# A change to a kernel

A Trainium2 kernel in Tile. Each change is traced through the code before it is run; then its result is given, and at the end why.

## The inputs

From the reference program:

~~~python
D_MODEL = 1024
BATCH = 1
SEQ = 2048
DEPTH = 1
DEC_BATCH = 8
DEC_SEQ = 16
PAST_LEN = 512
CHUNK = 64
Q_BLOCK = 128
EPS = 1e-6
D_SSD = 512
SSD_HEAD_DIM = 64
N_SSD_HEADS = D_SSD // SSD_HEAD_DIM
N_SSD_GROUPS = 2
SSD_HEADS_PER_GROUP = N_SSD_HEADS // N_SSD_GROUPS
D_STATE = 128
SSD_CONV_W = 4
SSD_CONV_DIM = D_SSD + 2 * N_SSD_GROUPS * D_STATE
D_FOX = 512
FOX_HEAD_DIM = 64
N_FOX_HEADS = D_FOX // FOX_HEAD_DIM
FOX_SCALE = FOX_HEAD_DIM ** -0.5
D_MIX = D_SSD + D_FOX
IN_COLS = D_SSD + SSD_CONV_DIM + N_SSD_HEADS + 3 * D_FOX + N_FOX_HEADS
D_FF = 2816
FFN_CONV_W = 3
kernel_name = 'hymba_ssd_fox_convffn_stream_step'
_drawn_inputs = setup_inputs
def setup_inputs(seed: int = 0) -> dict:
    key = jax.random.key(seed)
    ks = jax.random.split(key, 24)
    f32 = jnp.float32
    nrm = lambda k, shape, s=1.0: jax.random.normal(k, shape, f32) * s
    dt0 = jnp.exp(jax.random.uniform(ks[12], (DEPTH, N_SSD_HEADS), f32) * (math.log(0.1) - math.log(0.001)) + math.log(0.001))
    return {
        'x_prompt': nrm(ks[0], (BATCH, SEQ, D_MODEL)),
        'x_sample': nrm(ks[1], (DEC_BATCH, DEC_SEQ, D_MODEL)),
        'cache_fox_k': nrm(ks[2], (DEPTH, DEC_BATCH, PAST_LEN, N_FOX_HEADS, FOX_HEAD_DIM)),
        'cache_fox_v': nrm(ks[3], (DEPTH, DEC_BATCH, PAST_LEN, N_FOX_HEADS, FOX_HEAD_DIM)),
        'cache_fox_logf': jax.nn.log_sigmoid(nrm(ks[4], (DEPTH, DEC_BATCH, PAST_LEN, N_FOX_HEADS)) + 3.0),
        'state_ssd': nrm(ks[5], (DEPTH, DEC_BATCH, N_SSD_HEADS, SSD_HEAD_DIM, D_STATE), 0.5),
        'state_ssd_conv': nrm(ks[6], (DEPTH, DEC_BATCH, SSD_CONV_W - 1, SSD_CONV_DIM)),
        'state_ffn_conv': nrm(ks[7], (DEPTH, DEC_BATCH, FFN_CONV_W - 1, 2 * D_FF)),
        'norm1_g': 1.0 + nrm(ks[8], (DEPTH, D_MODEL), 0.02),
        'w_in': nrm(ks[9], (DEPTH, D_MODEL, IN_COLS), D_MODEL ** -0.5),
        'ssd_conv_w': nrm(ks[10], (DEPTH, SSD_CONV_W, SSD_CONV_DIM), SSD_CONV_W ** -0.5),
        'ssd_conv_b': nrm(ks[11], (DEPTH, SSD_CONV_DIM), 0.02),
        'ssd_dt_bias': dt0 + jnp.log(-jnp.expm1(-dt0)),
        'ssd_a_log': jnp.log(jax.random.uniform(ks[13], (DEPTH, N_SSD_HEADS), f32, 1.0, 16.0)),
        'ssd_d': 1.0 + nrm(ks[14], (DEPTH, N_SSD_HEADS), 0.1),
        'ssd_norm_g': 1.0 + nrm(ks[15], (DEPTH, D_SSD), 0.02),
        'fox_f_bias': jax.random.uniform(ks[16], (DEPTH, N_FOX_HEADS), f32, 1.0, 5.0),
        'w_out': nrm(ks[17], (DEPTH, D_MIX, D_MODEL), D_MIX ** -0.5),
        'norm2_g': 1.0 + nrm(ks[18], (DEPTH, D_MODEL), 0.02),
        'w_up': nrm(ks[19], (DEPTH, D_MODEL, 2 * D_FF), D_MODEL ** -0.5),
        'ffn_conv_w': nrm(ks[20], (DEPTH, FFN_CONV_W, 2 * D_FF), FFN_CONV_W ** -0.5),
        'ffn_conv_b': nrm(ks[21], (DEPTH, 2 * D_FF), 0.02),
        'w_down': nrm(ks[22], (DEPTH, D_FF, D_MODEL), D_FF ** -0.5),
        'final_norm_g': 1.0 + nrm(ks[23], (D_MODEL,), 0.02),
    }
def setup_inputs(seed=0):
    import zlib
    import numpy as np
    out = dict(_drawn_inputs(seed))
    spreads = {}
    factors = {'cache_fox_logf': 8.203,
     'ssd_norm_g': 3.718,
     'norm2_g': 2.874,
     'ffn_conv_b': 4.457,
     'final_norm_g': 8.437}
    for name, (base, spread) in spreads.items():
        noise = np.random.default_rng([zlib.crc32(name.encode()), seed]).standard_normal(out[name].shape)
        drawn = base * np.exp(spread * noise) if base else spread * noise
        out[name] = __import__('jax').numpy.asarray(drawn.astype(out[name].dtype))
    for name, factor in factors.items():
        out[name] = (out[name] * factor).astype(out[name].dtype)
    return out
~~~

## The kernel

This version passes the check below. Parts that the changes do not touch are left out, as marked.

~~~python
from contextlib import ExitStack
import concourse.bass as bass
import concourse.tile as tile
from concourse import mybir
from concourse.masks import make_identity
from concourse._compat import with_exitstack
F32 = mybir.dt.float32
F32R = mybir.dt.float32r
BF16 = mybir.dt.bfloat16
AF = mybir.ActivationFunctionType
ALU = mybir.AluOpType
AX = mybir.AxisListType
PSUM = bass.MemoryType.PSUM
DRAM = bass.MemoryType.DRAM
P = 128
D = 1024
KT = D // P
SEQ = 2048
NB = 8
# ... lines 20 to 22 left out
NTILE = TOK // P
SMP = NTILE - 1
# ... lines 25 to 27 left out
NFF = FF // P
# ... lines 29 to 31 left out
PAD1 = 4
PAD2 = 2
NPART = 4
# ... lines 35 to 40 left out
KB = 4
DQ = "sass"
YB = 9
WB = 6
XB = 1
QB = 4
PB = 5
WA = 3
# ... lines 49 to 54 left out
def hybrid_step(ctx: ExitStack, tc: tile.TileContext, i: dict, o: dict):
    nc = tc.nc
    V, S, G, T = nc.vector, nc.scalar, nc.gpsimd, nc.tensor
    dma, dW, dS, dA = ({"s": nc.sync, "a": nc.scalar, "g": nc.gpsimd}[x].dma_start for x in DQ)
    ctx.enter_context(nc.allow_non_contiguous_dma(reason="small layout moves"))
    dram = ctx.enter_context(tc.tile_pool(name="dram", bufs=1, space=DRAM))
# ... lines 61 to 67 left out
    mix_d = dram.tile([NTILE, P, KT, P], F32, name="mix_d")
# ... lines 69 to 72 left out
    const = ctx.enter_context(tc.tile_pool(name="const", bufs=1))
    ident = const.tile([P, P], F32, name="ident")
# ... lines 75 to 78 left out
    cb = B.enter_context(tc.tile_pool(name="cb", bufs=1, side="right"))
    ones = cb.tile([P, P], F32, name="ones")
    V.memset(ones, 1.0)
    g1c = cb.tile([P, KT], F32, name="g1c")
    nc.scalar.dma_start(g1c, i["g1c"])
    def split(src, hi, lo, heng, leng):
        if heng is S:
            S.copy(hi, src)
        else:
            heng.tensor_copy(hi, src)
        leng.tensor_sub(lo, src, hi.bitcast(F32))
    def split2(src, hi, lo, leng):
        S.copy(hi, src)
        m = src.shape[1] // 2
        for c in (slice(0, m), slice(m, 2 * m)):
            leng.tensor_sub(lo[:, c], src[:, c], hi[:, c].bitcast(F32))
    def rsq(ss, n):
        G.tensor_scalar(ss, ss, 1.0 / n, EPS, op0=ALU.mult, op1=ALU.add)
        G.tensor_tensor(ss, ss, mhalf[:, 0:ss.shape[1]], op=ALU.pow)
# ... lines 98 to 108 left out
    psb = B.enter_context(tc.tile_pool(name="psb", bufs=1, space=PSUM, side="right"))
    ap_ = A.enter_context(tc.tile_pool(name="a", bufs=1, reuse_waits="tile"))
    psa = A.enter_context(tc.tile_pool(name="psa", bufs=1, space=PSUM, reuse_waits="tile"))
    def at(shape, tag, bufs, dt=F32):
        return ap_.tile(shape, dt, tag=tag, name=tag, bufs=bufs)
# ... lines 114 to 117 left out
    def bt_(shape, tag, bufs, dt=F32):
        return bp.tile(shape, dt, tag=tag, name=tag, bufs=bufs)
# ... lines 120 to 125 left out
    def a_head(p):
        first = p == 0
        prev = wins_of[p - 1][-1] if p else None
        wins_of[p] = []
        todo = []
        for e, w in enumerate(part_windows(p)):
            todo.append((e, w, w[0] // P, 2, PAD1, i["xTw"][w[0] // 256]))
            if w[2]:
                todo.append((e, w, SMP, 1, PAD1 + w[1] - w[0], i["xTs"]))
        def load(e, w, c0, n, col, xsrc):
            xTs = []
            for kk in range(0, KT, 4):
                xT = at([P, 4, 256], "qk" if first and e and n == 2 else "xT", 2)
                dma(xT[:, :, :n * P], xsrc[:, kk:kk + 4])
                xTs.append(xT)
            return xTs
        def sizes_by_columns(n, xTs):
            sq = at([P, 2, 4, 256], "cmw", WA)
            for kk in range(2):
                S.activation(sq[:, kk, :, :n * P], xTs[kk][:, :, :n * P], AF.Square)
            pz = tpt()
            for c in range(n):
                for k in range(KT):
                    T.matmul(pz[:, c:c + 1], sq[:, k // 4, k % 4, c * P:(c + 1) * P], ones[:, 0:1], start=k == 0, stop=k == KT - 1)
            ss = at([P, 2], "ss", 4)
# ... lines 151 to 170 stand in the diff
            N = n * P
            if col == PAD1:
                W = win_width(w, PAD1)
                wt = at([P, 2, KT, W], f"nT{e}", 1, F32R)
                if not e and first:
                    V.memset(wt[:, :, :, 0:PAD1].bitcast(F32), 0.0)
                else:
                    pw, pt = wins_of[p][0] if e else prev
                    ed = PAD1 + pw[1] - pw[0]
                    V.tensor_copy(wt[:, :, :, 0:PAD1], pt[:, :, :, ed - PAD1:ed].bitcast(F32))
                wins_of[p].append((w, wt))
            wt = wins_of[p][e][1]
            pr = tpt()
            for c in range(n):
                T.matmul(pr[:, c * P:(c + 1) * P], ones, dgs[c], start=True, stop=True)
            for kk in range(0, KT, 4):
                xT = xTs[kk // 4]
                for k in range(4):
# ... lines 189 to 209 stand in the diff
        xTs = load(*todo[1])
        dgs = diagonals(ss[2:4])
        yield
        yield from rows(*todo[1], xTs, dgs)
        yield
    def gates(p, dtf):
        n = 5 if p == 0 else 4
        cs = [SMP] if p == 0 else []
        t = at([P, 5, 16], "g_t", 1)
        u = at([P, 5, 16], "g_u", 1)
        s = at([P, 5, 16], "g_s", 1)
        z = at([P, 5, 16], "g_z", 1)
        ac = at([P, 5, 16], "g_a", 1)
        t, u, s, z, ac = (x[:, :n] for x in (t, u, s, z, ac))
        V.tensor_add(t, dtf[:, :n], b16[:, None, :].to_broadcast([P, n, 16]))
# ... lines 225 to 230 stand in the diff
        V.tensor_mul(z, s, s)
# ... lines 232 to 237 stand in the diff
        ld = at([P, 5, 16], "g_ld", 1)[:, :n]
        V.tensor_mul(ld[:, :, 0:8], t[:, :, 0:8], abc[:, None, :].to_broadcast([P, n, 8]))
        V.tensor_scalar_mul(ld[:, :, 8:16], t[:, :, 8:16], -1.0)
        lf = at([P, 5, 8], "g_lf", 1)[:, :n]
        V.tensor_copy(lf, ld[:, :, 8:16])
# ... lines 243 to 248 stand in the diff
        T.matmul(pc[:, 128:192], ones, ld[:, 0:4].rearrange("p c x -> p (c x)"), start=True, stop=True)
        if p == 0:
            T.matmul(pc[:, 64:80], btri, ld[:, 4], start=True, stop=True)
            T.matmul(pc[:, 192:208], blk2, ld[:, 4], start=True, stop=True)
        ct = at([P, 2, 5, 16], "g_ct", 1)[:, :, :n]
        V.tensor_copy(ct, pc[:, 0:256].rearrange("p (a c x) -> p a c x", a=2, x=16)[:, :, :n])
        tp_ = at([P, 5, 8], "g_tp", 1)[:, :n]
        V.tensor_sub(tp_, ct[:, 1, :, 0:8], ct[:, 0, :, 0:8])
        regs = [(slice(0, 4), slice(4 * p, 4 * p + 4))] + ([(slice(4, 5), slice(SMP, SMP + 1))] if p == 0 else [])
        for a, b in regs:
            V.tensor_copy(dt_t[:, b], t[:, a, 0:8])
            V.tensor_copy(acs[:, b], ct[:, 0, a, 0:8])
# ... lines 261 to 266 stand in the diff
        pr = tpt()
        T.transpose(pr[0:8 * n, 0:P], an[:, 0:8 * n], ident)
        ar = at([40, P], "g_ar", 1)
        V.tensor_copy(ar[0:8 * n], pr[0:8 * n, 0:P])
        dS(ac_d[4 * p:4 * p + 4].rearrange("c h p -> (c h) p"), ar[0:32])
        if p == 0:
            dS(ac_d[SMP], ar[32:40])
        nf = at([P, 4, 8], "g_nf", 1)
        for c in range(4):
            V.scalar_tensor_tensor(nf[:, c], ct[:, 0, c, 8:16], -1.0, car, op0=ALU.mult, op1=ALU.subtract)
            V.tensor_add(car, car, ct[:, 1, c, 8:16])
        nh = at([P, 2, 32], "g_nh", 1, F32R)
        split(nf.rearrange("p c h -> p (c h)"), nh[:, 0], nh[:, 1], V, V)
        yield
        for a in range(2):
            pr = tpt()
            for c in range(4):
                T.transpose(pr[0:8, c * P:(c + 1) * P], nh[:, a, c * 8:(c + 1) * 8].bitcast(F32), ident)
# ... lines 285 to 293 left out
        T.matmul(pd[:, 0:64], ones, dm.rearrange("p b h -> p (b h)"), start=True, stop=True)
        S.activation(decs.rearrange("p b h -> p (b h)"), pd[:, 0:64], AF.Exp)
        clf = at([P, 512], "xT", 2)
        dma(clf[:, 0:256], i["clf"])
        pc = tpt()
        T.matmul(pc[:, 0:256], tri, clf[:, 0:256], start=True, stop=True)
        T.matmul(pc[:, 256:512], ones, clf[:, 0:256], start=True, stop=True)
        lcs = pc[:, 0:256].rearrange("p (b c h) -> p b c h", c=4, h=8)
        ltt = pc[:, 256:512].rearrange("p (b c h) -> p b c h", c=4, h=8)
        snf = at([P, 512], "xt", XB)[:, 0:256].rearrange("p (b h c) -> p b h c", h=8, c=4)
# ... lines 304 to 309 left out
        split(snf.rearrange("p b h c -> p (b h c)"), snh[:, 0], snh[:, 1], V, V)
        yield
        pr = tpt()
        for a in range(4):
            T.transpose(pr[:, a * P:(a + 1) * P], snh[:, a // 2, (a % 2) * P:(a % 2 + 1) * P].bitcast(F32), ident)
# ... lines 315 to 321 left out
        V.tensor_reduce(ow, ow8, op=ALU.add, axis=AX.X)
        V.scalar_tensor_tensor(ow, ct[:, 0, 4, 8:16], -1.0, ow, op0=ALU.mult, op1=ALU.subtract)
        owh = at([P, 2, 8], "g_owh", 1, F32R)
        split(ow, owh[:, 0], owh[:, 1], V, V)
        yield
        pr = tpt()
# ... lines 328 to 343 stand in the diff
                    a = PAD1 + (c * P if c != SMP else w[1]) - w[0]
                    for k in range(KT):
                        we = wm[k // 4][:, :, k % 4]
                        T.matmul(ps[:, :n], wt[:, 0, k, a:a + P], we[:, 0, :n], start=k == 0, stop=False)
                        T.matmul(ps[:, :n], wt[:, 0, k, a:a + P], we[:, 1, :n], start=False, stop=False)
                        T.matmul(ps[:, :n], wt[:, 1, k, a:a + P], we[:, 0, :n], start=False, stop=k == KT - 1)
                        if k == KT // 2 - 1:
# ... lines 351 to 356 stand in the diff
                vt = at([P, 256], "ev", 3)
                S.copy(vt, ps[:, 0:256])
                dS(o["v"][c][:, half * 256:(half + 1) * 256], vt)
                if half == 1:
                    V.tensor_copy(dtf[:, 4 if c == SMP else c % 4], ps[:, 256:272])
            return f
        def use_z(half):
            def f(ps, c):
                th = at([P, 256], "ev", 3)
                S.activation(th, ps[:, 0:256], AF.Tanh, scale=0.5)
                zt = at([P, 256], "ev", 3)
# ... lines 368 to 385 stand in the diff
                for k in range(KT):
                    wk = wt[:, :, k, PAD1 - pad:PAD1 - pad + W]
                    T.matmul(ps[:, :W], wc[:, 0, k, :], wk[:, 0], start=k == 0, stop=False)
                    T.matmul(ps[:, :W], wc[:, 0, k, :], wk[:, 1], start=False, stop=False)
                    T.matmul(ps[:, :W], wc[:, 1, k, :], wk[:, 0], start=False, stop=k == KT - 1)
                    if k == KT // 2 - 1:
# ... lines 392 to 397 stand in the diff
            def f(ps, w, W):
                n = w[1] - w[0]
                src = ps[:, 0:n]
                cc = slice(w[0] % 512, w[0] % 512 + n)
                S.activation(sp[:, 0, cc], src, AF.Copy, scale=sc)
                V.scalar_tensor_tensor(sp[:, 1, cc], src, sc, sp[:, 0, cc].bitcast(F32), op0=ALU.mult, op1=ALU.subtract)
                if kind:
                    kf = at([P, 256], "ev", 3)
                    S.copy(kf, src)
                    dS(kT_d[pair, :, w[0]:w[1]], kf)
                if w[2]:
                    st = at([P, 256], "ev", 3)
                    S.activation(st[:, 0:P], ps[:, W - P:W], AF.Copy, scale=sc)
                    dS((o["s_fox_kT"] if kind else qs_d)[pair], st[:, 0:P])
                if w[1] % 512:
                    return
                tt = slice(w[1] - 512, w[1])
                for e in range(2):
                    h = 2 * pair + e
                    hi, lo = (sp[e * 64:(e + 1) * 64, a].bitcast(F32) for a in range(2))
                    dS((k1_d if kind else q1_d)[h, 0, :, tt], hi if kind else lo)
                    dS((k1_d if kind else q1_d)[h, 1, :, tt], lo if kind else hi)
                    dS((k2_d if kind else q2_d)[h, 0:64, tt], hi)
            return f
        def use_x(ct):
            def f(ps, w, W):
                n = w[1] - w[0]
                ac = at([P, 384], "cac", 2)
                th = at([P, 384], "cth", 2)
                off = W - PAD1
                S.activation(ac[:, :off], ps[:, PAD1:W], AF.Identity, scale=cw1[:, ct, 3:4], bias=cw1[:, ct, 4:5])
                for j in range(3):
                    V.scalar_tensor_tensor(ac[:, 0:n], ps[:, 1 + j:1 + j + n], cw1[:, ct, j:j + 1], ac[:, 0:n],
                                           op0=ALU.mult, op1=ALU.add)
                if w[2]:
                    for j in range(3):
                        a = (3 - j) * NB
                        V.scalar_tensor_tensor(ac[:, n + a:off], ps[:, PAD1 + n:W - a], cw1[:, ct, j:j + 1], ac[:, n + a:off],
                                               op0=ALU.mult, op1=ALU.add)
                    V.tensor_add(ac[:, n:n + 24], ac[:, n:n + 24], sc1[:, ct].rearrange("p t b -> p (t b)"))
                S.activation(th[:, :off], ac[:, :off], AF.Tanh)
                V.scalar_tensor_tensor(th[:, :off], th[:, :off], 1.0, ac[:, :off], op0=ALU.add, op1=ALU.mult)
                c0 = w[0] // P
                dS(xb_d[c0:c0 + 2, :, ct, :].rearrange("c p t -> p c t"), th[:, 0:256].rearrange("p (c t) -> p c t", t=P))
                if w[2]:
                    dS(xb_d[SMP, :, ct, :], th[:, 256:384])
                    V.tensor_copy(cs1[:, ct, 3:27], ps[:, W - 24:W])
# ... lines 445 to 459 stand in the diff
    def ssd_chunk(c):
        smp = c == SMP
        xb = bt_([P, 8, P], "xb", 1)
        dma(xb, xb_d[c])
        zt = bt_([P, 512], "zt", 1)
# ... lines 465 to 470 stand in the diff
        pb = pss()
        for g in range(2):
            T.transpose(pb[:, g * P:(g + 1) * P], xb[:, 4 + g], ident)
        for g in range(2):
# ... lines 475 to 478 left out
        S.copy(bt, pb[:, 0:256])
# ... lines 480 to 486 left out
        for k in range(4):
            T.transpose(px[:, k * P:(k + 1) * P], xb[:, k], ident)
# ... lines 489 to 493 left out
        G.tensor_mul(h3(xe), h3(xd), b8(te[:, c]))
        yield
        yield
        py = pss()
        for h in range(8):
            for hf in range(2):
                T.matmul(py[hf * 64:(hf + 1) * 64, h * 64:(h + 1) * 64], sg[:, h, hf * 64:(hf + 1) * 64],
# ... lines 501 to 512 left out
        else:
            for b in range(NB):
                s0 = bt_([P, 512], "k12", KB)
                dma(s0, i["s0T"][b])
# ... lines 517 to 536 left out
        V.scalar_tensor_tensor(yt, yt, 0.5, zt, op0=ALU.mult, op1=ALU.mult)
        yield
        ss = bt_([P, 2], "ss", 2)
# ... lines 540 to 543 left out
        for g in range(2):
            gs = slice(g * 256, (g + 1) * 256)
# ... lines 546 to 554 left out
    def load_k(h, kb):
        k12 = bt_([P, 2, 528], "k12", KB, F32R)
# ... lines 557 to 560 left out
    def load_ks(h, kb):
        ks = bt_([P, 512], "ks", 3, F32R)
# ... lines 563 to 580 left out
    def s_phase(h, qb, done, rest):
# ... lines 582 to 584 left out
        for kb in range(qb + 1):
            ks = load_ks(h, kb)
# ... lines 587 to 614 left out
    late, chores, exps = [], [], []
# ... lines 616 to 620 left out
    def t_phase(h, qb, q12, yl, dn):
# ... lines 622 to 635 left out
        for kb in order:
            kk = load_k(h, kb)
            vr = load_v(h, kb)
            for jj in range(4):
# ... lines 640 to 649 left out
                first = kb == qb and jj == 0
                while len(late) >= (3 if late and late[0][0] == "first" else 2):
                    kind, a, x = late.pop(0)
                    if kind == "first":
                        a.append(psb.tile([P, 512], F32, tag="pv", name="pv", bufs=1))
# ... lines 655 to 657 left out
    def t_rest():
        while late:
            kind, a, x = late.pop(0)
# ... lines 661 to 663 left out
    def attention():
        done, rest = [], []
# ... lines 666 to 673 left out
        for n, (p, h) in enumerate(heads):
# ... lines 675 to 683 left out
            nxt = size[n + 1] if n + 1 < len(heads) else 0
            for _ in t_phase(h, p, done[n], yl, dn):
                k += 1
                if chores:
                    chores.pop(0)()
                while at_s < cum + size[n] + nxt * k // size[n] + LEAD:
                    next(ahead, None)
# ... lines 691 to 693 left out
            while len(done) <= n + 1 < len(heads):
                next(ahead, None)
        t_rest()
    def sample_attention():
        ex = bt_([P, 8, NT], "yt", 1)
        keep = bt_([P, NT], "keep", 1)
        G.affine_select(ex, bh3, pattern=[[-NT, 8], [-1, NT]], compare_op=ALU.is_ge, fill=0.0, base=0, channel_multiplier=1)
# ... lines 701 to 706 left out
        G.affine_select(e3, o3[0:8], pattern=[[-1, 8], [0, NT]], compare_op=ALU.is_equal, fill=0.0, base=0, channel_multiplier=1)
# ... lines 708 to 717 left out
        dma(qTs, qs_d.rearrange("j p t -> p j t"))
        kTs = bt_([P, 4, P], "yt", 1)
        dma(kTs, o["s_fox_kT"].rearrange("j p t -> p j t"))
        qbd = bt_([P, NB, 4, 2 * NT], "q12", QB)
        V.memset(qbd, 0.0)
        for e in range(2):
            rs = slice(e * 64, (e + 1) * 64)
            for j in range(4):
                V.tensor_copy(qbd[rs, :, j, e * NT:(e + 1) * NT], qTs[rs, j].rearrange("p (t b) -> p b t", b=NB))
        for b in range(NB):
            for a in range(2):
                dma(nfb[32 * a:32 * a + 8, 0:PAST].bitcast(F32), sf_d[a, b])
                V.tensor_copy(nfb[32 * a:32 * a + 8, PAST:], nfs[:, a].rearrange("p (t b) -> p b t", b=NB)[:, b])
            kT, vc = [], []
            for a in range(2):
                kt = bt_([P, 2, PAST + NT], "k12", KB)
                dma(kt[:, :, 0:PAST], i["ckT"][b, 2 * a:2 * a + 2].rearrange("j p k -> p j k"))
                V.tensor_copy(kt[:, :, PAST:], kTs.rearrange("p j (t b) -> p j b t", b=NB)[:, 2 * a:2 * a + 2, b])
                kT += [kt[:, 0], kt[:, 1]]
            vn = bt_([NT, 512], "yl", 2)
            dma(vn, o["v"][SMP].rearrange("(t b) d -> b t d", b=NB)[b])
            for a in range(2):
# ... lines 740 to 745 stand in the diff
                for j in range(4):
                    T.matmul(ps[e][32 * j:32 * j + 32, :HW], qbd[:, b, j], kT[j][:, cc], start=True, stop=False,
                             tile_position=(0, 32 * j))
                T.matmul(ps[e][:, :HW], eh, nfb[:, cc], start=False, stop=True)
# ... lines 750 to 756 left out
            for e in range(2):
                S.activation(pr[:, e * HW:(e + 1) * HW], ps[e][:, :HW], AF.Exp, bias=nm[:, 2:3], accum_out=nm[:, 3 + e:4 + e])
# ... lines 759 to 763 left out
            for c in range(4):
                T.transpose(pk[:, c * P:(c + 1) * P], pr[:, c * P:(c + 1) * P], ident)
            pT = bt_([P, 512], "pr", PB)
            S.copy(pT, pk)
            pk = pss()
            T.transpose(pk[0:NT, 0:P], pr[:, PAST:], ident)
# ... lines 770 to 772 left out
            pz = pss()
            for c in range(5):
                for j in range(4):
                    js = slice(j * P, (j + 1) * P)
                    T.matmul(pz[32 * j:32 * j + 32, 0:P], pT[:, c * P + 32 * j:c * P + 32 * j + 32] if c < 4 else pt5[:, 32 * j:32 * j + 32],
                             vc[c][:, js] if c < 4 else vn[:, js], start=c == 0, stop=c == 4, tile_position=(0, 32 * j))
            zs = bt_([P, 64], "zs", 2)
            V.tensor_scalar_mul(zs, pz[:, 0:64], nm[:, 6:7])
            V.scalar_tensor_tensor(zs, pz[:, 64:128], nm[:, 7:8], zs, op0=ALU.mult, op1=ALU.add)
            yield
            pk = pss()
            T.transpose(pk[0:64, 0:P], zs, ident)
            V.tensor_copy(ys.rearrange("p h (t b) -> p h t b", b=NB)[:, :, :, b], pk[0:64, 0:P].rearrange("p (h t) -> p h t", t=NT))
            yield
# ... lines 787 to 793 stand in the diff
            raws[k] = op.tile([P, D], F32, tag="raw", name="raw", bufs=2)
            dma(raws[k], i["w_out"][0, k * P:(k + 1) * P, :])
        load(0)
        load(1)
# ... lines 798 to 815 stand in the diff
        def part(e, k):
            cc = slice(e * 512, (e + 1) * 512)
            T.matmul(ps[e], mx[:, 0, k], wo[k][:, 0, cc], start=k == 0, stop=False)
            T.matmul(ps[e], mx[:, 0, k], wo[k][:, 1, cc], start=False, stop=False)
            T.matmul(ps[e], mx[:, 1, k], wo[k][:, 0, cc], start=False, stop=k == KT - 1)
        with tc.issue_after(after) if after is not None else ExitStack():
            if c >= 12 and c != SMP:
                for k in range(KT):
                    for e in range(2):
                        part(e, k)
            else:
                for e in range(2):
                    for k in range(KT):
# ... lines 829 to 834 stand in the diff
        dS(h_d[c], y)
    ys_ = {}
    nwin = []
    def prep(w, early=False):
        W = win_width(w, PAD2)
        wt = nTp.tile([P, 2, KT, W], F32R, tag="nT", name="nT")
# ... lines 841 to 847 left out
        for c in win_tiles(w):
            col = PAD2 + c * P - w[0] if c != SMP else sb
            nt = tp.tile([P, D], F32, tag="nt", name="nt")
            ss = tp.tile([P, 2], F32, tag="ss", name="ss")
            if early:
                dA(nt, h_d[c])
                for e in range(2):
                    jk = tp.tile([P, 512], F32, tag="ac0", name="ac")
                    S.activation(jk, nt[:, e * 512:(e + 1) * 512], AF.Square, accum_out=ss[:, e:e + 1])
                V.tensor_add(ss[:, 0:1], ss[:, 0:1], ss[:, 1:2])
                src = nt
            else:
                src = yp.tile([P, D], F32, tag="y", name="y")
                dA(src, h_d[c])
                ys_[c] = src
                S.activation(nt, src, AF.Square, accum_out=ss[:, 0:1])
            rsq(ss[:, 0:1], D)
            V.scalar_tensor_tensor(nt, src, ss[:, 0:1], g2B, op0=ALU.mult, op1=ALU.mult)
            for kk in range(2):
                ptt = psm.tile([P, 4, P], F32, tag="mm", name="tp")
                for k in range(4):
                    T.transpose(ptt[:, k, :], nt[:, (4 * kk + k) * P:(4 * kk + k + 1) * P], ident)
                split(ptt, wt[:, 0, 4 * kk:4 * kk + 4, col:col + P], wt[:, 1, 4 * kk:4 * kk + 4, col:col + P], S, V)
        nwin.append((w, wt))
    def load_w(src):
        raw = rp.tile([P, D], F32, tag="raw", name="raw")
        dW(raw, src)
        wr = bp3.tile([P, 2, D], F32R, tag="w", name="wr", bufs=WB)
        split(raw, wr[:, 0], wr[:, 1], S, G)
        return wr
    def up(f, wg, ht, base, w, wt):
# ... lines 879 to 882 left out
        for e in range(2):
            ct = f + e * NFF
            ps = psm.tile([P, 512], F32, tag="mm", name="mm")
            wc = wg[e].rearrange("p a (k c) -> p a k c", c=P)
            mm3(ps, lambda k: wc[:, 0, k, :], lambda k: wc[:, 1, k, :], wt, W, KT)
            ac = tp.tile([P, 512], F32, tag=f"ac{e}", name="ac")
            S.activation(ac[:, :off], ps[:, PAD2:W], AF.Identity, scale=cw2[:, ct, 2:3], bias=cw2[:, ct, 3:4])
            for j in range(2):
                V.scalar_tensor_tensor(ac[:, 0:n], ps[:, j:j + n], cw2[:, ct, j:j + 1], ac[:, 0:n], op0=ALU.mult, op1=ALU.add)
# ... lines 892 to 915 left out
    def finish(c):
        y = ys_.pop(c)
        nt = tp.tile([P, D], F32, tag="nt", name="nt")
        ss = tp.tile([P, 2], F32, tag="ss", name="ss")
        S.activation(nt, y, AF.Square, accum_out=ss[:, 0:1])
# ... lines 921 to 925 left out
    def ffn_part(x):
        part = FPARTS[x]
        tiles = [c for w in part for c in win_tiles(w)]
# ... lines 929 to 969 left out
    G.affine_select(tri, ones, pattern=[[1, P]], compare_op=ALU.is_ge, fill=0.0, base=0, channel_multiplier=-1)
# ... lines 971 to 976 left out
    G.affine_select(btri, blk2, pattern=[[1, P]], compare_op=ALU.is_ge, fill=0.0, base=0, channel_multiplier=-1)
    o3 = ones.rearrange("p (b t) -> p b t", t=NT)
    bh3 = cb.tile([P, 8, NT], F32, name="bh3")
    G.affine_select(bh3, o3, pattern=[[-NT, 8], [0, NT]], compare_op=ALU.is_ge, fill=0.0, base=0, channel_multiplier=1)
    G.affine_select(bh3, bh3, pattern=[[NT, 8], [0, NT]], compare_op=ALU.is_ge, fill=0.0, base=NT - 1, channel_multiplier=-1)
    identb = cb.tile([P, P], BF16, name="identb")
    V.tensor_copy(identb, ident)
    maskT = cb.tile([P, P], BF16, name="maskT")
    V.memset(maskT, 0.0)
    G.affine_select(maskT, maskT, pattern=[[-1, P]], compare_op=ALU.is_ge, fill=NEG, base=0, channel_multiplier=1)
    cw1 = cb.tile([P, 8, 5], F32, name="cw1")
    dma(cw1, i["cw1"])
    V.tensor_scalar_mul(cw1, cw1, 0.5)
    b16 = cb.tile([P, 16], F32, name="b16")
    dma(b16[:, 0:8], i["ssd_dt_bias"][0:1, :].to_broadcast([P, 8]))
    dma(b16[:, 8:16], i["fox_f_bias"][0:1, :].to_broadcast([P, 8]))
    abc = cb.tile([P, 8], F32, name="abc")
    dma(abc, i["ssd_a_log"][0:1, :].to_broadcast([P, 8]))
    S.activation(abc, abc, AF.Exp)
    V.tensor_scalar_mul(abc, abc, -1.0)
    dbc = cb.tile([P, 8], F32, name="dbc")
    dma(dbc, i["ssd_d"][0:1, :].to_broadcast([P, 8]))
    ngB = cb.tile([P, 512], F32, name="ngB")
    dma(ngB, i["ssd_norm_g"][0:1, :].to_broadcast([P, 512]))
# ... lines 1001 to 1013 left out
    s1 = at([P, 512], "xt", XB)[:, 0:192].rearrange("p (k t b) -> p k t b", k=8, b=NB)
    dma(s1, i["st1"])
# ... lines 1016 to 1024 left out
    def constant_rows():
# ... lines 1026 to 1028 left out
        for row, v in ((q2_d[:, 64:66], 0), (q2_d[:, 66:68], 1), (k2_d[:, 66:68], 0)):
            for c in range(4):
                dma(row.rearrange("h r k -> r h k")[:, :, c * 512:(c + 1) * 512], cst[:, v:v + 1].to_broadcast([2, H, 512]))
    def chain(*gs):
        for g in gs:
            yield from g
    def chunks(*cs):
        return chain(*(ssd_chunk(c) for c in cs))
    def part_steps(p):
        body = bodies[p]
        hd = a_head(p + 1) if p + 1 < NPART else None
# ... lines 1040 to 1046 stand in the diff
            return
        next(hd)
        yield ("wait", 1)
        next(hd)
        yield ("wait", 3)
        next(hd)
        yield ("wait", 1)
        next(hd)
        bodies.append(a_body(p + 1))
        for c in bodies[p + 1]:
            if c is None:
                return
            yield c
    def out_steps():
# ... lines 1061 to 1068 stand in the diff
        nonlocal tp, op, pso
        tp = F.enter_context(tc.tile_pool(name="t3", bufs=2, reuse_waits="tile"))
# ... lines 1071 to 1085 stand in the diff
        n = hold = 0
        stage, credit = 0, 0.0
        gen = part_steps(0)
        side, given, total, cnt, side_p = None, 0, 0, 0, -1
        for u in att:
            if u is None:
                credit += 3.0
            else:
                if u != side_p:
                    for _ in side or ():
                        pass
                    side_p = u
                    f, total = sides[u]
# ... lines 1099 to 1101 left out
                while given < total * cnt // (32 * (u + 1)):
                    next(side, None)
                    given += 1
                if hold:
                    hold -= 1
                    continue
                if gen is not None:
                    start = fill[stage - 1][2] if stage else 0
# ... lines 1110 to 1115 stand in the diff
                elif isinstance(c, tuple):
                    hold = c[1]
                else:
                    credit -= c
        for _ in side:
            pass
        if gen is not None:
            for _ in gen:
                pass
    B.close()
    one = F.enter_context(tc.tile_pool(name="o3", bufs=1, side="right", reuse_waits="tile"))
    g2B = one.tile([P, D], F32, name="g2B")
    dA(g2B, i["norm2_g"][0:1, :].to_broadcast([P, D]))
    yp = F.enter_context(tc.tile_pool(name="y3", bufs=YB, side="right", reuse_waits="tile"))
    nTp = F.enter_context(tc.tile_pool(name="nT2", bufs=2, side="right", reuse_waits="tile"))
    psm = F.enter_context(tc.tile_pool(name="psm3", bufs=5, space=PSUM, side="right", reuse_waits="tile"))
    for w, cs in zip(FPARTS[0], ((11, 12, 13), (14, 15))):
        prep(w, True)
        for c in cs:
            for _ in out_proj(c, None if c >= 12 else pv_ins[-1]):
                pass
    gfB = one.tile([P, D], F32, name="gfB")
    dA(gfB, i["final_norm_g"].rearrange("(a d) -> a d", a=1).to_broadcast([P, D]))
    cw2 = one.tile([P, 2 * NFF, 4], F32, name="cw2")
    dA(cw2, i["cw2"])
    s2 = tp.tile([P, 2 * NFF, 2, NB], F32, tag="nt", name="s2")
    dA(s2, i["st2"])
# ... lines 1143 to 1151 left out
    rp = F.enter_context(tc.tile_pool(name="r3", bufs=3, reuse_waits="tile"))
# ... lines 1153 to 1157 left out
def _lay_in(x):
    import numpy as np
    x = {k: np.asarray(v) for k, v in x.items()}
    def tiles_cm(w):
        n = w.shape[1] // P
        return w.reshape(KT, P, n, P).transpose(2, 1, 0, 3)
    def tiles_tm(w):
        return w.reshape(KT, P, w.shape[1]).transpose(1, 0, 2)
    w = x["w_in"][0]
    xs = x["x_sample"].transpose(1, 0, 2).reshape(P, D)
    xp = x["x_prompt"][0]
    a = {
        "xr": np.concatenate([xp, xs]).reshape(NTILE, P, D),
        "xTw": xp.reshape(8, 256, KT, P).transpose(0, 3, 2, 1),
        "xTs": xs.reshape(P, KT, P).transpose(2, 1, 0),
        "w_cm": np.concatenate([tiles_cm(w[:, C_Q:C_K]), tiles_cm(w[:, C_K:C_V]), tiles_cm(w[:, C_X:C_DT])]).reshape(16, P, D),
        "w_tm0": tiles_tm(np.concatenate([w[:, C_V + 256:C_F], w[:, C_DT:C_Q], w[:, C_F:]], axis=1)),
        "w_tm": np.stack([tiles_tm(w[:, c:c + 256]) for c in (C_V, C_Z, C_Z + 256)]),
# ... lines 1176 to 1226 left out
~~~

## The check

Each version is built for the chip and then run in the instruction-level simulator with its race detector on. The run must end, and the outputs must be finite and agree with the reference within bounds. A version can fail by a data race, a semaphore race, a deadlock, NaN or inf, wrong values, a read of memory that it has not written, or a refusal by the build. The simulator fills memory that was never written with NaN and refuses most reads of bytes that still belong to an earlier tile. Tile gives a tile its slot at its first write; tiles of one tag take their slots in the order in which the code first writes them, while other ready work may be reordered; a deadlock over slots is found when the kernel is built.

## Change 1, to the kernel above

~~~diff
--- before.py
+++ after.py
@@ -151,20 +151,18 @@
             V.tensor_scalar(ss[:, 0:n], pz[:, 0:n], 1.0 / D, EPS, op0=ALU.mult, op1=ALU.add)
             G.tensor_tensor(ss[:, 0:n], ss[:, 0:n], mhalf[:, 0:n], op=ALU.pow)
             return [ss[:, c:c + 1] for c in range(n)]
-        def sizes(c):
-            ss = at([P, 2], "ss", 4)
-            for hf in range(2):
-                xt = at([P, 512], "xt", XB)
-                dA(xt, i["xr"][c][:, hf * 512:(hf + 1) * 512])
-                S.activation(xt, xt, AF.Square, accum_out=ss[:, hf:hf + 1])
-            V.tensor_add(ss[:, 0:1], ss[:, 0:1], ss[:, 1:2])
-            rsq(ss[:, 0:1], D)
-            return ss[:, 0:1]
+        def half_row(n):
+            xt = at([P, 512], "xt", XB)
+            dma(xt, i["xr"][todo[0][2] + n // 2][:, n % 2 * 512:(n % 2 + 1) * 512])
+            return xt
         def diagonals(ss):
             dgs = []
             for x in ss:
                 dg = at([P, P], "dg", 2)
-                S.activation(dg, ident, AF.Identity, scale=x)
+                if first:
+                    V.tensor_scalar_mul(dg, ident, x)
+                else:
+                    S.activation(dg, ident, AF.Identity, scale=x)
                 dgs.append(dg)
             return dgs
         def rows(e, w, c0, n, col, xsrc, xTs, dgs):
@@ -189,21 +187,41 @@
                     V.scalar_tensor_tensor(xT[:, k, :N], xT[:, k, :N], g1c[:, kk + k:kk + k + 1], pr[:, :N],
                                            op0=ALU.mult, op1=ALU.mult)
                 split(xT[:, :, :N], wt[:, 0, kk:kk + 4, col:col + N], wt[:, 1, kk:kk + 4, col:col + N], S,
-                      V if kk else G)
+                      V if kk or first else G)
                 if not kk:
                     yield
         if first:
             for t in todo:
                 xTs = load(*t)
-                dgs = diagonals(sizes_by_columns(t[3], xTs))
+                if t is todo[0]:
+                    wload()
+                    wload()
+                ss = sizes_by_columns(t[3], xTs)
+                if t is todo[0]:
+                    wsplit()
+                dgs = diagonals(ss)
                 yield
                 for _ in rows(*t, xTs, dgs):
                     pass
+                if t is todo[0]:
+                    wsplit()
                 yield
             return
         xTs = load(*todo[0])
-        ss = [sizes(todo[0][2] + c) for c in range(4)]
-        yield
+        xt = half_row(0)
+        yield
+        ss = []
+        for n in range(8):
+            if n % 2 == 0:
+                x = at([P, 2], "ss", 4)
+            S.activation(xt, xt, AF.Square, accum_out=x[:, n % 2:n % 2 + 1])
+            if n < 7:
+                xt = half_row(n + 1)
+            if n % 2:
+                V.tensor_add(x[:, 0:1], x[:, 0:1], x[:, 1:2])
+                rsq(x[:, 0:1], D)
+                ss.append(x[:, 0:1])
+            yield
         dgs = diagonals(ss[0:2])
         yield
         yield from rows(*todo[0], xTs, dgs)
@@ -225,6 +243,7 @@
         V.tensor_scalar_mul(t[:, :, 8:16], t[:, :, 8:16], -1.0)
         S.activation(u, t, AF.Abs)
         S.activation(u, u, AF.Exp, scale=-1.0)
+        yield
         V.tensor_scalar_add(s, u, 2.0)
         V.reciprocal(s, s)
         V.tensor_mul(s, s, u)
@@ -232,6 +251,7 @@
         V.tensor_scalar_mul(ac, z, 1.0 / 17)
         for m in (15, 13, 11, 9, 7, 5, 3):
             V.scalar_tensor_tensor(ac, ac, 1.0 / m, z, op0=ALU.add, op1=ALU.mult)
+        yield
         V.scalar_tensor_tensor(ac, ac, 1.0, s, op0=ALU.add, op1=ALU.mult)
         V.tensor_scalar_max(t, t, 0.0)
         V.scalar_tensor_tensor(t, ac, 2.0, t, op0=ALU.mult, op1=ALU.add)
@@ -243,6 +263,7 @@
         dS(o["logf"][:, 4 * p:4 * p + 4], lf[:, 0:4])
         if p == 0:
             dS(o["logf"][:, SMP], lf[:, 4])
+        yield
         yield
         pc = tpt()
         T.matmul(pc[:, 0:64], tri, ld[:, 0:4].rearrange("p c x -> p (c x)"), start=True, stop=True)
@@ -261,6 +282,7 @@
             S.activation(te[:, b], tp_[:, a], AF.Exp)
             S.activation(ea[:, b], ct[:, 0, a, 0:8], AF.Exp)
         S.activation(dec[:, 4 * p:4 * p + 4], ct[:, 1, 0:4, 0:8], AF.Exp)
+        yield
         yield
         an = at([P, 40], "g_an", 1)
         V.tensor_copy(an[:, 0:8 * n].rearrange("p (c h) -> p c h", h=8), ct[:, 0, :, 0:8])
@@ -328,16 +350,48 @@
         for a in range(2):
             T.transpose(pr[0:8, a * P:(a + 1) * P], owh[:, a].bitcast(F32), ident)
         V.tensor_copy(nfs, pr[0:8, 0:256].rearrange("p (a t) -> p a t", a=2))
+    def queue_of_weights():
+        q = []
+        for p in range(NPART):
+            for x in ("v1", 0, "v0", 4, 1, 5, 2, 6, 3, 7, 8, "z0", 9, "z1", 10, 11, 12, 13, 14, 15):
+                if isinstance(x, int):
+                    q.append((i["w_cm"][x], None))
+                else:
+                    src, n = {"v1": (i["w_tm0"], 272), "v0": (i["w_tm"][0], 256), "z0": (i["w_tm"][1], 256),
+                              "z1": (i["w_tm"][2], 256)}[x]
+                    q += [(src[:, 4 * e:4 * e + 4], n) for e in range(2)]
+        return q
+    wq, raws, tiles, used = queue_of_weights(), [], [], [0]
+    def wload():
+        src, n = wq[len(raws)]
+        raw = at([P, 4 * 272], "craw", 2)
+        raw = raw[:, 0:D].rearrange("p (k c) -> p k c", c=P) if n is None else raw[:, 0:4 * n].rearrange("p (k c) -> p k c", c=n)
+        dma(raw, src.rearrange("p (k c) -> p k c", c=P) if n is None else src)
+        raws.append(raw)
+    def wsplit():
+        j = len(tiles)
+        n = wq[j][1]
+        if n is None:
+            we = at([P, 2, KT, P], "cmw", WA, F32R)
+        else:
+            we = at([P, 2, 4, n], "cmw", WA, F32R)
+        split2(raws[j], we[:, 0], we[:, 1], G)
+        tiles.append(we)
+    def pump():
+        if len(tiles) < len(raws) and len(tiles) - used[0] < WA:
+            wsplit()
+        while len(raws) < len(wq) and len(raws) - len(tiles) < 2:
+            wload()
+    def need(n):
+        while len(tiles) < used[0] + n:
+            if len(raws) == len(tiles):
+                wload()
+            wsplit()
+        return tiles[used[0]:used[0] + n]
     def a_body(p):
         wins = wins_of[p]
-        def proj_tm(src, n, use):
-            wm = []
-            for e in range(2):
-                raw = at([P, 4, 272], "craw", 2)
-                dW(raw[:, :, :n], src[:, 4 * e:4 * e + 4])
-                we = at([P, 2, 4, 272], "cmw", WA, F32R)
-                split2(raw[:, :, :n], we[:, 0, :, :n], we[:, 1, :, :n], G)
-                wm.append(we)
+        def proj_tm(n, use):
+            wm = need(2)
             for w, wt in wins:
                 for c in win_tiles(w):
                     ps = mmt()
@@ -351,6 +405,7 @@
                             yield 1.45
                     use(ps, c)
                     yield 1.45
+            used[0] += 2
         dtf = at([P, 5, 16], "dtf", 1)
         def use_v(half):
             def f(ps, c):
@@ -368,18 +423,8 @@
                 V.scalar_tensor_tensor(zt, th, 1.0, ps[:, 0:256], op0=ALU.add, op1=ALU.mult)
                 dS(z_d[c][:, half * 256:(half + 1) * 256], zt)
             return f
-        yield from proj_tm(i["w_tm0"], 272, use_v(1))
-        gs = gates(p, dtf)
-        next(gs)
-        yield from proj_tm(i["w_tm"][0], 256, use_v(0))
-        def load_cm(ct):
-            raw = at([P, 4 * 272], "craw", 2)
-            dW(raw[:, 0:D], i["w_cm"][ct])
-            wc = at([P, 2, KT, P], "cmw", WA, F32R)
-            split2(raw[:, 0:D].rearrange("p (k c) -> p k c", c=P), wc[:, 0], wc[:, 1], G)
-            return wc
-        def proj_cm(ct, use, pad):
-            wc = load_cm(ct)
+        def proj_cm(use, pad):
+            wc, = need(1)
             for w, wt in wins:
                 W = win_width(w, PAD1) - PAD1 + pad
                 ps = mmt()
@@ -392,6 +437,7 @@
                         yield W * 0.0055
                 use(ps, w, W)
                 yield W * 0.0055
+            used[0] += 1
         def use_qk(kind, pair):
             sc = 0.125 if kind == 0 else 1.0
             sp = at([P, 2, 512], "qk", 2, F32R)
@@ -445,15 +491,27 @@
                 if w[1] == SEQ:
                     V.tensor_copy(cs1[:, ct, 0:3], ps[:, W - 3:W])
             return f
-        for pair in range(4):
-            for ct, kind in ((pair, 0), (4 + pair, 1)):
-                next(gs, None)
-                yield from proj_cm(ct, use_qk(kind, pair), 0)
+        yield from proj_tm(272, use_v(1))
+        gs = gates(p, dtf)
+        def rest():
+            yield from proj_cm(use_qk(0, 0), 0)
+            yield from proj_tm(256, use_v(0))
+            yield from proj_cm(use_qk(1, 0), 0)
+            for pair in range(1, 4):
+                yield from proj_cm(use_qk(0, pair), 0)
+                yield from proj_cm(use_qk(1, pair), 0)
+        for c in rest():
+            next(gs, None)
+            yield c
+        for _ in gs:
+            pass
         yield None
-        for ct in range(8):
-            yield from proj_cm(8 + ct, use_x(ct), PAD1)
-        yield from proj_tm(i["w_tm"][1], 256, use_z(0))
-        yield from proj_tm(i["w_tm"][2], 256, use_z(1))
+        yield from proj_cm(use_x(0), PAD1)
+        yield from proj_tm(256, use_z(0))
+        yield from proj_cm(use_x(1), PAD1)
+        yield from proj_tm(256, use_z(1))
+        for ct in range(2, 8):
+            yield from proj_cm(use_x(ct), PAD1)
         if p == NPART - 1:
             dS(o["conv1"], cs1)
         yield None
@@ -465,6 +523,8 @@
         dma(zt, z_d[c])
         sg = bt_([P, 8, P], "sg", 1)
         dma(sg.rearrange("p h l -> p (h l)"), ac_d[c:c + 1].rearrange("c h p -> c (h p)").to_broadcast([P, D]))
+        yield
+        yield
         for h in range(8):
             S.activation(sg[:, h], sg[:, h], AF.Relu, scale=-1.0, bias=acs[:, c, h:h + 1])
         S.activation(sg, sg, AF.Exp, scale=-1.0)
@@ -740,6 +800,7 @@
                 vt = bt_([P, 2, 528], "k12", KB)
                 dma(vt[:, :, 0:512], i["cv"][b, a * 256:(a + 1) * 256].rearrange("(c p) d -> p c d", p=P))
                 vc += [vt[:, 0], vt[:, 1]]
+            yield
             ps = [pss(), pss()]
             for e in range(2):
                 cc = slice(e * HW, (e + 1) * HW)
@@ -787,7 +848,7 @@
         for h in range(H):
             dS(mix_d[SMP, (h % 2) * 64:(h % 2 + 1) * 64, 4 + h // 2, :], ys[:, h])
     tp = op = pso = None
-    wo = []
+    wo, ready = [], []
     def out_weights():
         raws = {}
         def load(k):
@@ -798,18 +859,26 @@
         yield ("wait", 3)
         for k in range(KT):
             w = op.tile([P, 2, D], F32R, tag="wo", name="wo", bufs=KT)
-            with tc.issue_after(exps[-1]):
-                split2(raws[k], w[:, 0], w[:, 1], G)
+            split(raws[k], w[:, 0], w[:, 1], G, G)
             wo.append(w)
             if k + 2 < KT:
                 load(k + 2)
             yield ("wait", 2)
-    def out_proj(c, after=None):
+    def out_rows(c):
         mr = op.tile([P, KT, P], F32, tag="raw", name="raw", bufs=2)
+        parts = [slice(0, KT - 1), slice(KT - 1, KT)] if 12 <= c < 16 else [slice(0, KT)]
+        for ks in parts:
+            dA(mr[:, ks], mix_d[c][:, ks])
+        yield
         mx = op.tile([P, 2, KT, P], F32R, tag="mx", name="mx", bufs=2)
-        for ks in ([slice(0, KT - 1), slice(KT - 1, KT)] if 12 <= c < 16 else [slice(0, KT)]):
-            dA(mr[:, ks], mix_d[c][:, ks])
+        for ks in parts:
             split(mr[:, ks], mx[:, 0, ks], mx[:, 1, ks], S, V)
+        yield mx
+    def out_proj(c, after=None, mx=None, nxt=None):
+        if mx is None:
+            g = out_rows(c)
+            next(g)
+            mx = next(g)
         y = op.tile([P, D], F32, tag="y", name="y", bufs=1)
         dA(y, i["xr"][c])
         ps = [pso.tile([P, 512], F32, tag="dn", name="dn") for _ in range(2)]
@@ -829,6 +898,8 @@
                         part(e, k)
                         if k % 2:
                             yield 1.36
+                        if e and k == 4 and nxt is not None:
+                            ready.append(next(nxt))
         for e in range(2):
             cc = slice(e * 512, (e + 1) * 512)
             V.tensor_add(y[:, cc], y[:, cc], ps[e])
@@ -1040,7 +1111,7 @@
         for k, c in enumerate(body):
             if c is None:
                 break
-            if k in (12, 40) and hd:
+            if hd and (k >= 8 and k % 2 == 0 and k <= 24 or k == 40):
                 next(hd)
             yield c
         if not hd:
@@ -1061,8 +1132,17 @@
         A.close()
         open_out()
         yield from out_weights()
-        for c in [SMP] + list(range(11)):
-            yield from out_proj(c)
+        cs = [SMP] + list(range(11))
+        g = out_rows(cs[0])
+        next(g)
+        yield ("wait", 3)
+        mx = next(g)
+        for n, c in enumerate(cs):
+            g = out_rows(cs[n + 1]) if n + 1 < len(cs) else None
+            if g:
+                next(g)
+            yield from out_proj(c, None, mx, g)
+            mx = ready.pop() if g else None
     F = ExitStack()
     O = ExitStack()
     def open_out():
@@ -1071,15 +1151,16 @@
         op = O.enter_context(tc.tile_pool(name="op", bufs=1, reuse_waits="tile"))
         pso = O.enter_context(tc.tile_pool(name="pso", bufs=3, space=PSUM, reuse_waits="tile"))
     fill = [(0, 157.0, 20), (1, 140.0, 80), (2, 140.0, 172), (3, 69.0, 216), (4, 132.0, 318)]
-    sides = {0: (sample_attention, 5 * NB + 1), 1: (lambda: chunks(SMP, 0, 1, 2), 49), 2: (lambda: chunks(3, 4, 5, 6, 7), 51),
-             3: (lambda: chunks(*range(8, 16)), 81)}
-    with tc.manual_schedule(engines={nc.tensor.engine}):
+    sides = {0: (sample_attention, 6 * NB + 1), 1: (lambda: chunks(SMP, 0, 1), 45), 2: (lambda: chunks(2, 3, 4, 5, 6), 61),
+             3: (lambda: chunks(*range(7, 16)), 109)}
+    with tc.manual_schedule(engines={e.engine for e in (T, S, V)}):
         bodies = [a_body(0)]
         for k, c in enumerate(bodies[0]):
             if c is None:
                 break
             if k < 4:
                 next(head0)
+            pump()
             if k == 12:
                 constant_rows()
         att = attention()
@@ -1110,6 +1191,8 @@
                     credit += fill[stage][1] / (fill[stage][2] - start)
             while gen is not None and credit > 0 and not hold:
                 c = next(gen, None)
+                if stage < 4:
+                    pump()
                 if c is None:
                     stage += 1
                     gen = (part_steps(stage) if stage < NPART else out_steps()) if stage < len(fill) else None
~~~

### Trace

1. The diff, hunk by hunk.
 - a_head: `sizes` becomes `half_row` on tag "xt" with `dma`. `diagonals` uses V for part 0. The split's low half moves to V for part 0. `wload`/`wsplit` calls enter the first head. Later heads gain yields.
 - gates: four extra yields.
 - A weight queue (`wq, raws, tiles, used`) uses "craw" (2 slots) and "cmw" (WA slots). `need` and `pump` replace the loads inside `proj_tm` and `proj_cm`.
 - a_body: projections are reordered and gates run between pieces.
 - ssd_chunk and sample_attention: extra yields.
 - out_weights: the split runs on G, G. `out_rows` is separated from `out_proj`, with `ready` passing `mx`.
 - part_steps: `next(hd)` at k = 8, 10, ..., 24 and 40.
 - out_steps: one row of prefetch.
 - `sides` is repartitioned. `manual_schedule` covers T, S and V. `pump()` enters both loops.

2. Later head: does the number of yields match the number of `next` calls? Yields are one after load, eight in the n loop, one after diagonals and one inside `rows` at kk = 0. Part_steps calls `next` at 8, 10, ..., 24, which is nine times, and at k = 40, which makes ten. Four more follow in the tail. After the tenth come: the mid-`rows` yield (11th), the one after load(todo[1]) and its diagonals (12th), its mid-`rows` (13th) and the last (14th). Ten plus four is 14, so the count fits. `xt` has XB = 1 slot, and `half_row(n + 1)` is emitted after the Square that reads the previous tile, so that slot frees.

3. Queue order against consumption. `wq` runs v1, 0, v0, 4, 1, 5, 2, 6, 3, 7, 8, z0, 9, z1, 10..15. The body consumes v(272), qk(0,0), v0, qk(1,0), then pairs 1 to 3 as 1,5,2,6,3,7, then x0 = 8, z0, x1 = 9, z1, 10..15. They agree. Entries per part: four two-tile entries plus 16 single ones, 24 tiles.

4. Shapes in `wsplit`. A `we` of [P,2,KT,P] is indexed `wc[:, 0, k, :]`; [P,2,4,n] is indexed `wm[k // 4][:, :, k % 4]`. The raw views are [P, k, c], and `split2` halves dim 1 (8 or 4). These fit. G reads SBUF only, which is legal.

5. Slots of "cmw". The kernel has `WA = 3`, unchanged. Who takes slots? `sq = at([P, 2, 4, 256], "cmw", WA)` in `sizes_by_columns`, and every `we` in `wsplit`. Question: can a `sq` be requested while three weight tiles are live? The first head runs `sizes_by_columns` once per todo entry.

6. How many todo entries has part 0, and how far is head0 before the loop? `gates` has `cs = [SMP] if p == 0`, so one window of part 0 carries `w[2]`. Part 0 spans 512 tokens in 256-token windows (`xTw[w[0] // 256]`), so there are two window entries and one sample entry: three. Each gives two yields, six in total. The loop does four bare `next(head0)` calls. More than two earlier calls would exhaust the generator. Fewer than two would leave `wins_of[0]` without its first window, because `wins_of[p].append((w, wt))` happens in `rows`, between the two yields. The lines making the earlier calls are left out, but two is the only count the printed code admits.

7. State after those two calls (todo[0]): `wload` twice, sq0 written and read, `wsplit` twice. So raws = 2, tiles = 2 (v1a, v1b), used = 0. Slots: sq0 free again after its matmuls, v1a and v1b live.

8. The loop by hand.
 - k = 0: `need(2)` returns tiles 0 and 1. Chunk 0 reaches its middle yield. `next(head0)` runs load and sizes of todo[1]: sq1 takes the third slot and its matmuls are emitted. `pump()`: `len(tiles) < len(raws)` is 2 < 2, false. Two `wload`s give raws = 4.
 - k = 1: chunk 0 ends. `next(head0)` does the rows of todo[1]. `pump()`: 2 < 4 and `len(tiles) - used[0] < WA` is 2 < 3, so `wsplit()` writes tile 2 (w_cm[0]) into the slot sq1 releases. Live: v1a, v1b, tile 2. All three slots are held by weights.
 - k = 2: chunk 1 reaches its middle yield. `next(head0)` enters todo[2], and `sizes_by_columns` writes sq2, also tag "cmw". No slot is free.

9. When could one free up? `used[0] += 2` is reached only after `proj_tm` has passed over all of `wins`. Tile 2 is read by `proj_cm(use_qk(0, 0), 0)`, later still. v1a and v1b are read for every chunk of both windows, the one carrying todo[2]'s columns included. A slot is released only after all accessors of its tile. Those matmuls read `wt` columns written by `rows` for todo[2], which need `dgs` from `ss`, which comes from the matmuls over sq2.

10. Does reordering open the cycle? sq2 waits for v1a, v1b or tile 2. The last v1 readers wait for the normalised columns that sq2 produces. That is a data dependence, whatever the engine order. T in program order adds a second edge, since sq2's matmuls stand before window 1's. Tile 2 cannot yield to sq2, because tiles of a tag are first written in code order and tile 2 is written at k = 1. Tile 2's readers stand behind the same matmuls on T. So the cycle stands whichever entry carries the sample: that is entry two or three, and the last entry is always read by v1.

11. Did the earlier text have this? There the first `proj_tm` held two tiles and sq the third; the next weights were made only after that projection. The new `pump` limit counts weight tiles up to WA and leaves nothing for sq.

12. Remaining places, briefly. `out_rows` shares tag "raw" (2) and "mx" (2): `mr` of row n + 1 is loaded before row n's matmuls and its split comes at k = 4 of e = 1, one ahead, so two slots suffice. For `c` from 11 to 15 the `mx is None` branch applies. `diagonals` on V takes a [P,1] fp32 scalar from SBUF, which is legal. In `rest`, `next(gs, None)` runs for the first time only after a qk piece, by which point dtf is full.

13. Weighing. The slot cycle on "cmw" at the third entry of head0 is certain on every schedule and is met when the build assigns slots. Nothing found elsewhere comes before it. The forecast is a deadlock found at build time, with the one reservation that head0's opening calls and `part_windows` are in unprinted lines.

Verdict before the run: it deadlocks (chance of passing: 5 in 100).

### Result

The version deadlocked.

~~~text
DeadlockException: Deadlock detected!
Tile v_2917 (needed by I-2918, InstMemset from kernel.py::628) is waiting for a slot of tag 'v' (without tag= or offset=, a tile's tag is its name) of pool 'b' (bufs=3); all of that tag's slots are held by v_1711, v_2269, v_2756.
Tile xT_719 (needed by I-720, InstDMACopy from kernel.py::319) is waiting for a slot of tag 'xT' (without tag= or offset=, a tile's tag is its name) of pool 'a' (bufs=2); all of that tag's slots are held by xT_325, xT_327.
Tile cmw_329 (needed by I-330, InstActivation from kernel.py::145) is waiting for a slot of tag 'cmw' (without tag= or offset=, a tile's tag is its name) of pool 'a' (bufs=3); all of that tag's slots are held by cmw_134, cmw_159, cmw_306.
Tile craw_490 (needed by I-491, InstDMACopy from kernel.py::369) is waiting for a slot of tag 'craw' (without tag= or offset=, a tile's tag is its name) of pool 'a' (bufs=2); all of that tag's slots are held by craw_271, craw_310.
If the tiles on a line above must be live at the same time, raise bufs= for their tag or give some of them another tag.
  line 1306, in kernel: with _tile.TileContext(nc, schedule_with_timeline_sim=True) as tc:
~~~

## Trying a fix

Step 8 found this: cmw_329 is sq2, behind the Square of line 145, and cmw_134, cmw_159 and cmw_306 are v1a, v1b and tile 2. The pump() at k = 1 took the third slot; it must wait until sq2 is emitted at k = 2.

~~~diff
--- before.py
+++ after.py
@@ -1161,5 +1161,6 @@
             if k < 4:
                 next(head0)
-            pump()
+            if k != 1:
+                pump()
             if k == 12:
                 constant_rows()
~~~

At k = 0 pump() only loads. At k = 2 sq2 comes first, and tile 2 follows it into the slot that its matmuls release; later heads make no sq. One risk was hidden: the new yield in sample_attention keeps up to four k12 tiles across attention steps. With 49 side steps over 32, each new load_k likely falls after six side steps per batch, when none is held. Left-out yields keep this uncertain. Chance of passing: 77 in 100.

The patched version passed the check.

The run confirms that holding back the one `pump()` at k = 1 cures the fault for the check; the patched version was not run on a chip. It gives up splitting the third weight at that step, and one early refill of "craw" with it. The test `k != 1` rests on left-out lines: head0's opening calls and the shape of `todo`. The forecast's "k12" risk also leans on left-out yields; this run met no deadlock there, which does not prove the spacing.

## Why change 1 failed

By the stated Tile rules, first writes within a tag follow code order, and a slot is free only after the last use of its tile. A wait closes on itself when the held tiles' last readers need what the waiting tile produces.

Before the change, the projection made its own two weights in `proj_tm` and the next ones only after it had passed every window. That left the third of the `WA = 3` slots to `sq`.

On a chip. The build stops while the instructions are being ordered, so no program exists and nothing reaches a chip.

The trace in hindsight. Steps 8 to 10 decided it and hold: the split at k = 1 precedes the third entry's `sq`, and the cycle closes through `wt`. The patched version passed with only that call of `pump()` held back.

Recounted: 14 yields against 9 + 1 + 4 calls, 24 weight tiles per part, and 2 < 3 in `pump()`.

Step 6 inferred head0's two opening calls and three entries from left-out lines; the message and the passing run fit that. Step 8 does not list the load that `pump()` makes after its split at k = 1. The reservation in step 13 about `part_windows` did not change the outcome. The later places in step 12 could not be judged from the failed build; in the patched version they passed the check.

To carry over. When a prefetch queue may fill every slot of a tag, check each other writer of that tag: if the last use of every held tile waits, through data or engine order, for that writer's result, the slots never free.
